# A change to a kernel

A Trainium2 kernel in raw Bass. Each change is traced through the code before it is run; then its result is given, and at the end why.

## The inputs

From the reference program:

~~~python
D_MODEL = 1024
BATCH = 1
SEQ = 256
DEPTH = 2
GRID_W = 64
CTX_LEN = 256
HEAD_DIM = 64
MIX_WIDTH = D_MODEL
A_HEADS = MIX_WIDTH // (2 * HEAD_DIM)
A_WIDTH = A_HEADS * HEAD_DIM
DECAY_LORA = 64
ICLR_LORA = 64
GATE_LORA = 128
B_HEADS = MIX_WIDTH // (2 * HEAD_DIM)
B_KV_HEADS = 2
WINDOW = 128
BLOCK = 128
C_HEADS = MIX_WIDTH // (2 * HEAD_DIM)
NA_KH = 8
NA_KW = 16
NA_QC = 16
NA_KC = 32
D_HEADS = MIX_WIDTH // (2 * HEAD_DIM)
D_KV_HEADS = 2
D_FF = 4 * D_MODEL
ROPE_BASE = 10000.0
NORM_EPS = 1e-6
GN_EPS = 64e-5
NEG_INF = -1e30
ATTN_SCALE = HEAD_DIM ** -0.5
N_EVEN = (DEPTH + 1) // 2
N_ODD = DEPTH // 2
A_IN = 3 * A_WIDTH + 2 * DECAY_LORA + 2 * ICLR_LORA + GATE_LORA
B_IN = (B_HEADS + 2 * B_KV_HEADS) * HEAD_DIM
C_IN = 3 * C_HEADS * HEAD_DIM
D_IN = (D_HEADS + 2 * D_KV_HEADS) * HEAD_DIM
EVEN_IN = A_IN + B_IN
ODD_IN = C_IN + D_IN
DEPTH_2 = 1
NSA_HEADS = 8
NSA_KV_GROUPS = 2
NSA_GROUP = NSA_HEADS // NSA_KV_GROUPS
NSA_HEAD_DIM = 64
ROPE_THETA = 500000.0
def setup_inputs(seed=0):
    out = dict(first_inputs(seed))
    for name, value in second_inputs(seed + 1).items():
        if name != "x":
            out[name + "_2"] = value
    return out
def setup_inputs(seed=0):
    import zlib
    import numpy as np
    out = dict(_drawn_inputs(seed))
    spreads = {}
    factors = {'a_w2': 8.0,
     'a_a0': 4.377,
     'a_gn_w': 3.195,
     'a_gn_b': 6.48,
     'b_sink': 8.0,
     'd_q_gain': 8.0,
     'd_k_gain': 8.0,
     'norm_mix_w_2': 4.207,
     'cmp_pe_k_2': 64.0,
     'cmp_pe_v_2': 64.0,
     'ret_gn_w_2': 8.0,
     'norm_ffn_w_2': 13.117,
     'ffn_conv_b_2': 26.881,
     'norm_final_w_2': 7.788,
     'c_rpb': 3.006}
    for name, (base, spread) in spreads.items():
        noise = np.random.default_rng([zlib.crc32(name.encode()), seed]).standard_normal(out[name].shape)
        drawn = base * np.exp(spread * noise) if base else spread * noise
        out[name] = jnp.asarray(drawn.astype(out[name].dtype))
    for name, factor in factors.items():
        out[name] = (out[name] * factor).astype(out[name].dtype)
    return out
~~~

## The kernel

This version passes the check below. Parts that the changes do not touch are left out, as marked.

~~~python
def program(nc, I, C, out):
    import math
    import concourse.bass as bass
    from concourse import mybir
    from contextlib import ExitStack
    F32, F32R = mybir.dt.float32, mybir.dt.float32r
    ALU = mybir.AluOpType
    ACT = mybir.ActivationFunctionType
    AX = mybir.AxisListType
    MUL, ADD, SUB, MAX = ALU.mult, ALU.add, ALU.subtract, ALU.max
    ctx = ExitStack()
    AREA = 53200
    WIN = []
    with ExitStack() as under:
        for i in range(AREA // 2048):
            WIN.append(under.enter_context(nc.sbuf_tensor(f"window{i}", [128, 2048], F32R)))
    arena = ctx.enter_context(nc.sbuf_tensor("arena", [128, AREA], F32))
    extra = ctx.enter_context(nc.sbuf_tensor("extra", [128, 3584], F32))
    banks = [ctx.enter_context(nc.psum_tensor(f"bank{i}", [128, 512], F32)) for i in range(8)]
    class Op:
        def __init__(self, fn, waits, compute):
            self.fn, self.waits, self.compute, self.marked, self.value = fn, waits, compute, False, 0
    class Queue:
        def __init__(self, name, chain):
            self.name, self.chain, self.ops, self.tail, self.owed = name, chain, [], None, []
            self.sem = ctx.enter_context(nc.semaphore("s_" + name))
        def add(self, fn, after=(), compute=True, place=None):
            waits = [t for t in after if t is not None]
            if place is None:
# ... lines 30 to 41 left out
            return (self, op)
        def last(self):
            return None if self.tail is None else (self, self.tail)
    PE, VE, SC, GP, SP = Queue("pe", False), Queue("ve", True), Queue("sc", True), Queue("gp", True), Queue("sp", False)
    ENG = [PE, VE, SC, GP]
    def done():
        return [q.last() for q in ENG if q.last() is not None]
    def barrier():
        t = done()
        for q in ENG:
            q.owed = [x for x in t if x[0] is not q] + q.owed
    n_sem = [0]
    def new_sem():
        n_sem[0] += 1
        return ctx.enter_context(nc.semaphore(f"s_d{n_sem[0]}"))
    def load(q, pairs, after=()):
        s = new_sem()
        for i, (dst, src) in enumerate(pairs):
            q.add(lambda e, dst=dst, src=src: e.dma_start(dst, src).then_inc(s, 16) and None,
                  after if i == 0 else (), compute=False)
        return ("dma", s, 16 * len(pairs))
    top = [0]
    def sb(*shape):
        n = 1
        for x in shape:
            n *= x
        a = arena[:, top[0]:top[0] + n]
        top[0] += n
        assert top[0] <= AREA, top[0]
        if len(shape) == 2:
            a = a.rearrange("p (a b) -> p a b", a=shape[0])
        elif len(shape) == 3:
            a = a.rearrange("p (a b c) -> p a b c", a=shape[0], b=shape[1])
        return a
    def sb_aligned(*shape):
        top[0] = (top[0] + 2047) // 2048 * 2048
        return sb(*shape)
    def rr(a, dt=None):
        c = a.offset % AREA
        span = sum((n - 1) * step for step, n in list(a.ap)[1:])
        assert c // 2048 == (c + span) // 2048 < len(WIN), (c, span)
        w = WIN[c // 2048][:, :]
        if dt is not None:
            w = w.bitcast(dt)
        ap = [list(x) for x in a.ap]
        ap[0][0] = w.ap[0][0]
        return bass.AP(tensor=w.tensor, offset=(a.offset // AREA) * 2048 + c % 2048, ap=ap)
    class Pair:
        def __init__(self, hi, lo):
            self.hi, self.lo = hi, lo
    idle = [(b, ()) for b in banks]
    def take():
        assert idle, "no bank"
        return idle.pop(0)
    def give(b, *t):
        idle.append((b, t))
    def mm(o, l, r, start=True, stop=True, after=(), skip=False):
        return PE.add(lambda e: e.matmul(o, l, r, start=start, stop=stop, skip_group_check=skip), after)
    def tr(o, i, idn, after=()):
        return PE.add(lambda e: e.transpose(o, i, idn), after)
    def act(o, i, f, after=(), **k):
        return SC.add(lambda e: e.activation(o, i, f, **k), after)
    def tt(o, a, b, op, after=(), q=VE):
        return q.add(lambda e: e.tensor_tensor(o, a, b, op), after)
    def ts(o, a, s1, s2, op0, op1=None, after=(), q=VE):
        if op1 is None:
            return q.add(lambda e: e.tensor_scalar(o, a, s1, None, op0), after)
        return q.add(lambda e: e.tensor_scalar(o, a, s1, s2, op0, op1), after)
    def stt(o, a, s, b, op0, op1, after=(), q=VE):
        return q.add(lambda e: e.scalar_tensor_tensor(out=o, in0=a, scalar=s, in1=b, op0=op0, op1=op1), after)
    def cp(o, i, after=(), q=VE):
        if q is SC:
            return act(o, i, ACT.Copy, after)
        return q.add(lambda e: e.tensor_copy(o, i), after)
    def recip(o, i, after=()):
        return VE.add(lambda e: e.reciprocal(o, i), after)
    def rmax(o, i, after=()):
        return VE.add(lambda e: e.tensor_reduce(o, i, AX.X, MAX), after)
    def zero(o, after=(), q=GP, v=0.0):
        return q.add(lambda e: e.memset(o, v), after)
    flip = [0]
    def ev(o, i, after=()):
        flip[0] ^= 1
        return cp(o, i, after, SC if flip[0] else VE)
    def split(raw, hi, lo, after, q=None):
        t = act(rr(hi), raw, ACT.Copy, after)
        return tt(rr(lo), raw, rr(hi, F32), SUB, [t], q=q or VE)
    xt_at = top[0]
    XT, XH = sb(8, 512), sb(8, 512)
    X = Pair(XH, XT)
    NSLOT = 4
    RING = [sb(2048) for _ in range(NSLOT)]
    ring_top = top[0]
    HIGH = [sb(2048) for _ in range(3)]
    high_top = top[0]
    h_at = top[0]
    H = sb(4, 1024)
    gb_at = top[0]
    GB = sb(2, 1024)
    VC = sb(512)
    MOD = [sb(48, 2), sb(48, 2)]
    DER = sb(8, 8, 2)
    SSQ = sb(4, 4)
    RS = sb(4, 4)
    DIAG = extra[:, 2048:2560].rearrange("p (a b) -> p a b", a=4)
    SV = sb(8, 32)
    arow, arow_free = [sb(256), sb(256)], [None, None]
    sel = sb(2)
    tiny = sb(64)
    ident = sb(128)
    bones = sb(128)
    JUNK = extra[:, 2560:3584]
    ring_sem = [new_sem() for _ in range(NSLOT)]
    ring_n = [0] * NSLOT
    ring_free = [()] * NSLOT
    ring_at = [0]
    live = list(range(NSLOT))
    class Slot:
        pass
    def wload(parts):
        s = live[ring_at[0] % len(live)]
        ring_at[0] += 1
        for i, (dst, src) in enumerate(parts(RING[s])):
            SP.add(lambda e, dst=dst, src=src, s=s: e.dma_start(dst, src).then_inc(ring_sem[s], 16) and None,
                   ring_free[s] if i == 0 else (), compute=False)
            ring_n[s] += 16
        w = Slot()
        w.i, w.ap, w.tok, w.high = s, RING[s], ("dma", ring_sem[s], ring_n[s]), None
        return w
    def wfree(w, t):
        ring_free[w.i] = (t,)
        if w.high is not None:
            high_free[w.high] = (t,)
    high_free, high_at = [()] * 3, [0]
    early = [None]
    def part_ways(w, n):
        i = high_at[0] % 3
        high_at[0] += 1
        raw, hi = w.ap[:, 0:n], HIGH[i][:, 0:n]
        sc, ve = early[0] or (None, None)
        t = SC.add(lambda e: e.activation(rr(hi), raw, ACT.Copy), [w.tok, *high_free[i]], place=sc)
        t = VE.add(lambda e: e.tensor_tensor(rr(raw), raw, rr(hi, F32), SUB), [t], place=ve)
        early[0] = (SC.ops[-1], VE.ops[-1])
        w.high, w.tok = i, t
        return hi
    def cols(W, c0, n, k0=0, nk=8, whole=False):
        src = W[k0 * 128:(k0 + nk) * 128, c0:c0 + n].rearrange("(k p) f -> p k f", p=128)
        w = wload(lambda r: [(r[:, 0:nk * n].rearrange("p (k f) -> p k f", k=nk), src)])
        w.v = w.ap[:, 0:nk * n].rearrange("p (k f) -> p k f", k=nk)
        if whole:
            early[0] = (SC.ops[-1], VE.ops[-1]) if VE.ops else None
        else:
            w.v = Pair(part_ways(w, nk * n).rearrange("p (k f) -> p k f", k=nk), w.v)
        w.nk = nk
        return w
    def cols_of(W, pieces, nk=8):
        tot = sum(n for _, n in pieces)
        def parts(r):
            v = r[:, 0:nk * tot].rearrange("p (k f) -> p k f", k=nk)
            at, res = 0, []
            for c0, n in pieces:
                res.append((v[:, :, at:at + n], W[0:nk * 128, c0:c0 + n].rearrange("(k p) f -> p k f", p=128)))
                at += n
            return res
# ... lines 206 to 208 left out
        w.nk = nk
        return w
    def mm3(o, l, r, start, stop, after=()):
        mm(o, rr(l[0]), rr(r[0]), start, False, after)
        mm(o, rr(l[0]), rr(r[1]), False, False)
        return mm(o, rr(l[1]), rr(r[0]), False, stop)
    def fm(w, f0, x, n, after=()):
        b, free = take()
        for k in range(w.nk):
            t = mm3(b[:, 0:n], [a[:, k, f0:f0 + 128] for a in (w.v.hi, w.v.lo)], [a[:, k, 0:n] for a in (x.hi, x.lo)],
                    k == 0, k == w.nk - 1, [w.tok, *free, *after] if k == 0 else ())
        return b, t
    def tm(w, f0, nf, x, tok, after=()):
        b, free = take()
        s = slice(tok * 128, tok * 128 + 128)
        for k in range(w.nk):
            t = mm3(b[:, 0:nf], [a[:, k, s] for a in (x.hi, x.lo)], [a[:, k, f0:f0 + nf] for a in (w.v.hi, w.v.lo)],
                    k == 0, k == w.nk - 1, [w.tok, *free, *after] if k == 0 else ())
        return b, t
    def by_tokens(w, f0, x, ntok, tmp):
        b, t = fm(w, f0, x, ntok * 128)
        t = cp(tmp[:, 0:ntok * 128], b[:, 0:ntok * 128], [t], SC)
        give(b, t)
        b, free = take()
        for k in range(ntok):
            t = tr(b[:, k * 128:k * 128 + 128], tmp[:, k * 128:k * 128 + 128], ident, [t, *free] if k == 0 else ())
        return b, t
    t_id = load(SP, [(ident, C["ident"])])
    def load_h(after=()):
        return load(SC, [(H[:, 0:2, :], I["x"][0].rearrange("(t p) d -> p t d", p=128)),
                         (H[:, 2:4, :], I["ctx"][0].rearrange("(t p) d -> p t d", p=128))], after)
    mark = top[0]
    VR = [sb(128) for _ in range(4)]
    place, row, pairs = {}, 0, []
    def vec(name, ap):
        nonlocal row
        n = ap.shape[0]
        place[name] = (row, n)
        done_ = 0
        while done_ < n:
            m = min(n - done_, 128 - row % 128)
            pairs.append((VR[row // 128][row % 128:row % 128 + m, :], ap[done_:done_ + m, :]))
            row += m
            done_ += m
    def rows(ap):
        return ap.rearrange("(n q) -> n q", q=128)
    vec("c", rows(I["c"][0]))
    vec("c_ctx", rows(I["c_ctx"]))
    t_v0 = load(SP, pairs + [(sel, C["sel"])])
    pairs = []
    for g in ("b_ada", "g_pre_mix", "g_post_mix", "g_pre_ff", "g_post_ff"):
        r, n = row, I[g].shape[1] // 128
        vec(g, I[g].rearrange("i (n q) -> (i n) q", q=128))
        for i in range(2):
            place[g + str(i)] = (r + i * n, n)
    for g in ("a_mu_prev", "a_mu_next", "a_k_k", "a_k_a", "a_gn_w", "a_gn_b"):
        vec(g, rows(I[g][0]))
    for g in ("a_w0", "a_a0"):
        vec(g, I[g][0].rearrange("d (n q) -> (d n) q", q=128))
    vec("a_r_k", I["a_r_k"][0].rearrange("(n a) q -> n (a q)", a=2))
    for g in ("norm_mix_w_2", "norm_ffn_w_2", "ffn_conv_b_2"):
        vec(g, rows(I[g][0]))
    vec("norm_final_w_2", rows(I["norm_final_w_2"]))
    vec("ffn_conv_w_2", I["ffn_conv_w_2"][0].rearrange("j (n q) -> (j n) q", q=128))
    vec("ret_gn_w_2", I["ret_gn_w_2"][0].rearrange("h (n q) -> (h n) q", q=128))
    for g in ("cmp_pe_k_2", "cmp_pe_v_2"):
        vec(g, I[g][0].rearrange("(n a) q -> n (a q)", a=2))
    for g in ("d_q_gain", "d_k_gain"):
        place[g] = (row, 1)
        for a in range(2):
            pairs.append((VR[row // 128][row % 128:row % 128 + 1, a * 64:a * 64 + 64], I[g]))
        row += 1
    assert row <= 512
    t_v = load(SC, pairs)
    t_h = load_h()
    t_bones = load(SC, [(bones, C["bones"])])
    b, free = take()
    t = tr(b[:, 0:16], VR[0][0:16, :], ident[0:16, 0:16], [t_v0, t_id, *free])
    t0 = cp(VC[:, 0:16], b[:, 0:16], [t])
    give(b, t0)
    def col(name, j=0, n=1):
        r = place[name][0]
        return VC[:, r + j:r + j + n]
    act(SV[:, :, 0], col("c", 0, 8), ACT.Silu, [t0, zero(SV, q=VE)])
    t_sv = act(SV[:, :, 1], col("c_ctx", 0, 8), ACT.Silu)
    b, free = take()
    for i in range(4):
        n = min(128, row - i * 128)
        t = tr(b[:, i * 128:i * 128 + n], VR[i][0:n, :], ident[0:n, 0:n], [t_v, *free] if i == 0 else ())
    t = cp(VC[:, 16:row], b[:, 16:row], [t])
    give(b, t)
    t_vc = t
    def modulation(i, f0=0, f1=24):
        last = None
        for s in range(f0, f1):
            w = cols(I["w_ada"][i], s * 256, 256, whole=True)
            b, free = take()
            for k in range(8):
                q = 32 * (k % 4)
                t = mm(b[q:q + 32, 0:256], SV[:, k, :], w.v[:, k, :], k < 4, k >= 4, [w.tok, t_sv, *free] if k == 0 else ())
            wfree(w, t)
            r = arow[s % 2]
            t = cp(r, b[:, 0:256], [t, arow_free[s % 2]], SC)
            give(b, t)
            if last is not None:
                turn_row(i, *last)
            last = s, t
            yield
        turn_row(i, *last)
    def turn_row(i, s, t):
        r = arow[s % 2]
        b, free = take()
        for f in range(2):
            t = mm(b[:, 2 * f:2 * f + 2], r[:, f * 128:f * 128 + 128], sel, after=[t, t_id, *free])
        arow_free[s % 2] = t
        bias = col("b_ada" + str(i), 2 * s, 2).unsqueeze(2).to_broadcast([128, 2, 2])
        t = tt(MOD[i][:, 2 * s:2 * s + 2, :], b[:, 0:4].rearrange("p (a s) -> p a s", s=2), bias, ADD, [t])
        give(b, t)
    def run(*gens):
        gens = list(gens)
        while gens:
            for g in list(gens):
                if next(g, done) is done:
                    gens.remove(g)
    def advance(gens):
        return [g for g in gens[::-1] if next(g, done) is not done][::-1]
    def staggered_(gens):
        going, gens = [], list(gens)
        while gens or going:
            if gens:
                going.append(gens.pop(0))
            going = advance(going)
            yield
    def staggered(gens):
        run(staggered_(gens))
    def slowed(g):
        for x in g:
            yield
            yield
    def by(n, g):
        for i, x in enumerate(g):
            if i % n == n - 1:
                yield x
    gain_made = []
    def gains(i, g, part, d):
        gain_made[:] = [stt(DER[:, d, :, :], MOD[i][:, part * 8:part * 8 + 8, :], 1.0,
                            col(g + str(i), 0, 8).unsqueeze(2).to_broadcast([128, 8, 2]), ADD, MUL)]
    def spread(vecs, dst, after=()):
        for half in range(2):
            b, free = take()
            for j in range(4):
                t = mm(b[:, j * 128:j * 128 + 128], vecs(half * 4 + j).to_broadcast([128, 128]), ident,
                       after=[*after, *free] if j == 0 else ())
            t = ev(dst[:, half * 512:half * 512 + 512], b[:, :], [t])
            give(b, t)
        return t
    def gate_cols(i, g, part):
        d = 4 + 2 * i + (part == 5)
        return d, tt(DER[:, d, :, :], MOD[i][:, part * 8:part * 8 + 8, :],
                     col(g + str(i), 0, 8).unsqueeze(2).to_broadcast([128, 8, 2]), MUL)
    def gate_rows(dt, streams, after):
        d, t = dt
        for s in range(streams):
            spread(lambda k: DER[:, d, k, s:s + 1], GB[:, s, :], [t, *after])
    def rstd_of(x, n, eps, k, junk, after=()):
        a, b_ = tiny[:, 4 * k:4 * k + 1], tiny[:, 4 * k + 1:4 * k + 2]
        t = act(junk, x, ACT.Square, after, accum_out=a)
        t = ts(b_, a, 1.0 / n, eps, MUL, ADD, [t])
        t = act(b_, b_, ACT.Sqrt, [t])
        return recip(tiny[:, 4 * k + 2:4 * k + 3], b_, [t]), tiny[:, 4 * k + 2:4 * k + 3]
    def turn(src, ntok, dst, gain=None, shift=None, after=(), nf=8):
        for k in range(ntok):
            for q in range(0, nf, 4):
# ... lines 382 to 404 left out
    def x_ready():
        r = x_made[-8:]
        return r
    def normed(k, gain, shift, before=None, after=()):
        t = before(k) if before else None
        yield
        t = act(JUNK, H[:, k, :], ACT.Square, [t, *after], accum_out=RS[:, k, 0:1])
        yield
        t = ts(RS[:, k, 1:2], RS[:, k, 0:1], 1.0 / 1024, 1e-6, MUL, ADD, [t])
        t = act(RS[:, k, 1:2], RS[:, k, 1:2], ACT.Sqrt, [t])
        t = recip(RS[:, k, 2:3], RS[:, k, 1:2], [t])
        t = ts(DIAG[:, k, :], ident, RS[:, k, 2:3], None, MUL, None, after)
        yield
        s, made = 0 if k < 2 else 1, []
        for q in (0, 4):
            b, free = take()
            for j in range(4):
                tp = mm(b[:, j * 128:j * 128 + 128], H[:, k, (q + j) * 128:(q + j) * 128 + 128], DIAG[:, k, :],
                        after=[t, *free] if j == 0 else ())
            for j in range(4):
                o, i, g = X.lo[:, q + j, k * 128:k * 128 + 128], b[:, j * 128:j * 128 + 128], gain(q + j, s)
                if q:
                    t1 = act(o, i, ACT.Identity, [tp, *after, *gain_made], scale=g, bias=shift(q + j, s) if shift else 0.0)
                elif shift:
                    t1 = ts(o, i, g, shift(q + j, s), MUL, ADD, [tp, *after])
                else:
                    t1 = ts(o, i, g, None, MUL, None, [tp, *after])
            give(b, t1)
            made.append(t1)
        yield
        parts = [[a[:, q:q + 4, k * 128:k * 128 + 128] for a in (X.lo, X.hi)] for q in (0, 4)]
        th = [act(rr(hi), lo, ACT.Copy, [t]) for (lo, hi), t in zip(parts, made)]
        yield
        for (lo, hi), t, q in zip(parts, th, (VE, VE)):
            x_made.append(tt(rr(lo), lo, rr(hi, F32), SUB, [t], q=q))
        yield
    def norm_turn(ntok, gain, shift, before=None, after=()):
        staggered(normed(k, gain, shift, before, after) for k in range(ntok))
        return x_ready()
    def residual(O, after=()):
        def add(k):
            t = VE.add(lambda e: e.tensor_reduce(RS[:, k, 0:1], SSQ[:, k, :], AX.X, ADD), [SC.last()])
            t = ts(RS[:, k, 1:2], RS[:, k, 0:1], 1.0 / 1024, 1e-6, MUL, ADD, [t])
            t = act(RS[:, k, 1:2], RS[:, k, 1:2], ACT.Sqrt, [t])
            t = recip(RS[:, k, 2:3], RS[:, k, 1:2], [t])
            return stt(H[:, k, :], O[:, k, :], RS[:, k, 2:3], H[:, k, :], MUL, ADD, after)
        return add
    def out_proj(parts, x, ntok, O, after, ready=None, add=False, gate=False, then=()):
        going = []
        for c in range(4):
            bs = [take() for _ in range(ntok)]
            at, tot = 0, sum(p[2] for p in parts)
            for W, k0, nk in parts:
                w = cols(W, c * 256, 256, k0, nk)
                end = c == 3 and at + nk == tot
                steps = [(k, m) for m in range(ntok) for k in range(nk)] if end else [(k, m) for k in range(nk) for m in range(ntok)]
                for k, m_ in steps:
                    b, free = bs[m_]
                    s, i = slice(m_ * 128, m_ * 128 + 128), at + k
                    dep = [w.tok, *free, *after] if k == 0 else []
                    t = mm3(b[:, 0:256], [a[:, i, s] for a in (x.hi, x.lo)], [a[:, k, :] for a in (w.v.hi, w.v.lo)],
                            i == 0, i == tot - 1, dep + (ready[i] if ready and c == 0 else []))
                    if end and k == nk - 1:
                        out_block(O, c, m_, b, t, add, gate)
                        if then:
                            going.append(then[m_])
                            going = advance(going)
                at += nk
                wfree(w, t)
            if c < 3:
                for m_ in range(ntok):
                    out_block(O, c, m_, bs[m_][0], t, add, gate)
        while going:
            going = advance(going)
    def out_block(O, c, m_, b, t, add, gate):
        s = slice(c * 256, c * 256 + 256)
        o, i, r = O[:, m_, s], b[:, 0:256], GB[:, m_ // 2, s]
        if add:
            te = tt(o, o, i, ADD, [t])
            give(b, te)
            if gate:
                te = act(JUNK[:, s], o, ACT.Square, [te], accum_out=SSQ[:, m_, c:c + 1])
                tt(o, o, r, MUL, [te])
        elif gate:
            te = act(JUNK[:, s], i, ACT.Square, [t], accum_out=SSQ[:, m_, c:c + 1])
            te = tt(o, i, r, MUL, [te])
            give(b, te)
        else:
            te = ev(o, i, [t])
            give(b, te)
    def ffn(i, ntok, xr, gain, shift):
# ... lines 496 to 498 left out
        O = sb(ntok, 1024)
        W = I["w_ff2"][i]
        gate = gate_cols(i, "g_post_ff", 5)
# ... lines 502 to 531 left out
    def attend(items, after):
        NP, NT = 4, 3
        P = [GB.rearrange("p a b -> p (a b)")[:, i * 512:i * 512 + 512] for i in range(NP)]
        PT = [extra[:, i * 512:i * 512 + 512] for i in range(NT)]
        st = sb(NP, 8)
        p_free, pt_free = [()] * NP, [()] * NT
        ready, obank = {}, [None]
# ... lines 539 to 570 left out
        def second(i):
            it = items[i]
            b, free = take()
            for x, (c0, kw, _) in enumerate(it["kts"]):
                t = tr(b[0:kw, x * 128:x * 128 + 128], P[i % NP][:, c0:c0 + kw], ident,
                       [ready[i], *free] if x == 0 else ())
            p_free[i % NP] = (t,)
            nk = len(it["kts"])
            kw = max(k for _, k, _ in it["kts"])
            t = act(PT[i % NT][0:kw, 0:nk * 128], b[0:kw, 0:nk * 128], ACT.Copy, [t, *pt_free[i % NT], *(after if i < NT else ())])
            give(b, t)
            ready[i] = t
# ... lines 583 to 606 left out
    def rotate(x, n, R, cos, sin, tmp, after, outs=None):
        b, free = take()
        t = mm(b[:, 0:n], R, x, after=[*after, *free])
        t1 = tt(tmp, b[:, 0:n], sin, MUL, [t])
        give(b, t1)
        tt(x, x, cos, MUL)
        for i, o in enumerate(outs or ()):
            s = slice(64 * i, 64 * i + 64)
            t = tt(o[s], x[s], tmp[s], ADD)
        return t if outs else tt(x, x, tmp, ADD)
    def head_sums(x, sq, n, after, scale=None):
        k = {} if scale is None else {"scale": scale}
        t = act(sq, x, ACT.Square, after, **k)
        b, free = take()
        t = mm(b[:, 0:n], bones, sq, after=[t, *free])
        return b, t
    stores = []
    at_x = lambda i: (lambda f, s: DER[:, i, f, s:s + 1], lambda f, s: MOD[i][:, f, s:s + 1])
    tiles = [normed(k, *at_x(0), after=[t_h]) for k in range(4)]
    for n in range(3):
        for g in tiles:
            next(g)
    run(modulation(0, 0, 8))
    top[0] = mark
    gains(0, "g_pre_mix", 1, 0)
    staggered(tiles)
    xr = x_ready()
    m_layer = top[0]
    OT = sb_aligned(8, 512)
    m_out = top[0]
    pA = sb(15, 512)
    m_b = top[0]
    qB, qZ = sb(4, 256), sb(8, 512)
    kB = sb(2, 512)
    vB = sb(4, 128)
    PT0 = GB[:, 0, 0:512]
# ... lines 643 to 645 left out
    t_z = zero(qZ, done())
    t_c = load(SC, [(Rx, C["Rax"]), (cosx, C["cosax"]), (sinx, C["sinax"]), (wmask, C["wmask"]),
                    (snk[0:1, :], I["b_sink"])], done())
    tt(mu0, col("a_mu_prev", 0, 15), col("a_mu_next", 0, 15), ADD)
    ts(mu0, mu0, -1.0, 1.0, MUL, ADD)
    W = I["w_in_even"][0]
# ... lines 652 to 682 left out
        t1 = ev(kB[:, g, :], b[:, :], [t])
# ... lines 684 to 688 left out
    t1 = ev(vB, b[:, :].rearrange("p (k f) -> p k f", k=4), [t])
    give(b, t1)
    b, free = take()
# ... lines 692 to 699 left out
    def b_rotate():
        t = [t_c, *done()]
        for j in range(4):
            rotate(qB[:, j, :], 256, Rx, cosx, sinx, tmp, t, [qZ[:, 2 * j + i, 0:256] for i in range(2)])
            yield
        for g in range(2):
            rotate(kB[:, g, 0:256], 256, Rx, cosx, sinx, tmp, t)
            yield
        yield from by(3, attend(items, [VE.last()]))
    items = []
    for pair in range(4):
# ... lines 711 to 719 left out
        for h in (2 * pair, 2 * pair + 1):
            po, g = 64 * (h % 2), h // 4
            for qt in range(2):
                q = qZ[:, h, 256 + qt * 128:256 + qt * 128 + 128]
                items.append(dict(
                    n=256, mms=[(q, kB[:, g, 256:512], 0, 256)],
                    sink=snkb[:, h:h + 1], po=po, oc=qt * 128, begin=True, end=True,
                    kts=[(k * 128, 128, vB[:, 2 + k, g * 64:g * 64 + 64]) for k in range(2)],
                    open=h % 2 == 0 and qt == 0, close=OT[:, 4 + pair, 256:512] if h % 2 and qt else None))
    run(a_proj(), b_rotate(), slowed(modulation(0, 8, 16)))
    barrier()
    top[0] = m_b
    CH0 = math.exp(-0.5)
    NCH = 4
    del live[1:]
    spare = [(xt_at, xt_at + 8192), (ring_top - 6144, high_top), (h_at, h_at + 4096), (gb_at, gb_at + 2048)]
    def sp(*shape):
        n = 1
        for x in shape:
            n *= x
        for i, (a0, a1) in enumerate(spare):
            if a1 - a0 >= n:
                spare[i] = (a0 + n, a1)
                keep, top[0] = top[0], a0
                r = sb(*shape)
                top[0] = keep
                return r
        return sb(*shape)
    wide = [extra[:, i * 1024:i * 1024 + 1024] for i in range(3)]
    AR = [[sp(2, 512) for _ in range(2)], [a.rearrange("p (a b) -> p a b", a=2) for a in wide[0:2]]]
    BE = [[sp(512) for _ in range(2)], [wide[2][:, 0:512], wide[2][:, 512:1024]]]
    KA = [[sp(512) for _ in range(2)] for _ in range(2)]
    ET, FF, RT = [[sp(8, 128) for _ in range(2)] for _ in range(3)]
    VB = [sp(8, 128) for _ in range(2)]
    kb, sg, cu, ex, kk = [sp(512) for _ in range(5)]
    w2s, a2s, g2s, scanm = [sp(512) for _ in range(4)]
    tri, lvl = sp(2, 2, 128), sp(2, 6, 64)
    PC = sp(2, 8)
    Zb = extra[:, 3072:3584].rearrange("p (a b c) -> p a b c", a=2, b=2)
    ka1 = sp(4)
    start = done()
    t_c = load(SP, [(w2s, I["a_w2"][0].rearrange("d l c -> (d l) c")), (a2s, I["a_a2"][0].rearrange("d l c -> (d l) c")),
                    (g2s, I["a_g2"][0]), (scanm, C["scanm"]), (lvl, C["lvl"]), (tri, C["tri"])], start)
    for a in VB:
        t_zero = zero(a, start)
    sets = []
    for _ in range(4):
        z = Slot()
        z.P, z.Q, z.T, z.TT, z.LT, z.LK, z.MB, z.MK = [sp(NCH, 128) for _ in range(8)]
        zero(z.P, start)
        z.free = [zero(z.Q)]
        sets.append(z)
    ts(ka1, col("a_k_a", 0, 4), -1.0, 1.0, MUL, ADD)
    c8 = lambda a: a.rearrange("p (c t) -> p c t", t=64)
    v4 = lambda b: b[:, :].rearrange("p (c t) -> p c t", t=128)
    twice = lambda a: a.unsqueeze(2).to_broadcast([128, NCH, 2, 64])
    two = lambda a: a.rearrange("p c (h t) -> p c h t", h=2)
    HV = [(0, 64), (64, 128)]
    def product(l, r, after):
        b, free = take()
        l, r = (x if isinstance(x, list) else [x] for x in (l, r))
        for c in range(NCH):
            for i in range(len(l)):
                t = mm(b[:, c * 128:c * 128 + 128], l[i](c), r[i](c), i == 0, i == len(l) - 1,
                       [*after, *free] if c == 0 and i == 0 else ())
        return b, t
    def turned(src, dst, after):
        b, free = take()
        for c in range(3):
            mm(b[:, c * 128:c * 128 + 128], src[:, c * 64:c * 64 + 128], ident, after=[*after, *free] if c == 0 else ())
        mm(b[0:64, 384:512], src[:, 192:256], ident)
        t = mm(b[64:128, 384:512], src[:, 0:64], ident)
        cp(dst[0:64, :, 0:64], v4(b)[0:64, :, 0:64], [t], SC)
        cp(dst[64:128, 1:4, 64:128], v4(b)[64:128, 0:3, 64:128], (), SC)
        t = cp(dst[64:128, 0, 64:128], v4(b)[64:128, 3, 64:128], (), SC)
        give(b, t)
        return t
    at_ = lambda m: (lambda c: m[:, c, :])
    def unit(z, p, d, half, prepared):
# ... lines 799 to 803 left out
        for h0, h1 in HV:
            cp(z.P[h0:h1, :, h0:h1], bev[h0:h1], [*z.free, *prepared], SC)
            cp(z.Q[h0:h1, :, h0:h1], kav[h0:h1], [*z.free, *prepared], GP)
        dep = [SC.last(), GP.last(), *prepared, *z.free]
        yield
        b, t = product(at_(z.P), at_(arv), dep)
        tl = tt(two(z.LT), twice(v4(b)[:, :, 0:64]), two(tri[:, d, 0:1, :].to_broadcast([128, NCH, 128])), MUL, [t, t_c])
        b2, t2 = product(at_(z.Q), at_(arv), dep)
        t = cp(two(z.MB), twice(v4(b)[:, :, 64:128]), [tl], SC)
        give(b, t)
        cp(two(z.LK), twice(v4(b2)[:, :, 0:64]), [t2], SC)
        t2 = cp(two(z.MK), twice(v4(b2)[:, :, 64:128]), (), SC)
        give(b2, t2)
        for m, i in ((z.LK, 0), (z.MB, 1), (z.MK, 1)):
            tm_ = tt(two(m), two(m), two(tri[:, d, i:i + 1, :].to_broadcast([128, NCH, 128])), MUL, [t2, t_c], q=GP)
        yield
        lm = lambda d_, l: lvl[:, d_, l, :].unsqueeze(1).unsqueeze(1).to_broadcast([128, NCH, 2, 64])
        idc = ident.unsqueeze(1).to_broadcast([128, NCH, 128])
        b, free = take()
        for c in range(NCH):
            t = tr(b[:, c * 128:c * 128 + 128], z.LT[:, c, :], ident, [tl, *free] if c == 0 else ())
        tt(two(z.T), two(v4(b)), lm(d, 0), MUL, [t])
        give(b, VE.last())
        tt(z.T, idc, z.T, SUB)
        tt(two(z.TT), two(z.LT), lm(1 - d, 0), MUL)
        t = tt(z.TT, idc, z.TT, SUB)
        yield
        for l in range(1, 6):
            b, t = product(at_(z.LT), at_(z.T), [t])
            t = tt(two(z.P), two(v4(b)), lm(d, l), MUL, [t])
            give(b, t)
            yield
            if l < 5:
                b, t1 = product(at_(z.TT), at_(z.P), [t])
            b2, t2 = product(at_(z.P), at_(z.TT), [t])
            if l < 5:
                t1 = tt(z.T, z.T, v4(b), SUB, [t1])
                give(b, t1)
            t = tt(z.TT, z.TT, v4(b2), SUB, [t2])
            give(b2, t)
            yield
        b, t1 = product(at_(z.LK), at_(vv), [t, tm_])
        t1 = cp(z.Q, v4(b), [t1], SC)
        give(b, t1)
        t2 = turned(ar[d][:, 0, w0:w1], z.LT, [t])
        yield
        b, t3 = product(at_(z.TT), at_(z.LT), [t2])
        t3 = act(z.P, v4(b), ACT.Copy, [t3], scale=-1.0)
        give(b, t3)
        b, t4 = product(at_(z.TT), at_(z.Q), [t1])
        t4 = act(z.T, v4(b), ACT.Copy, [t4], scale=-1.0)
        give(b, t4)
# ... lines 856 to 876 left out
        z.free = [t]
    def prepare(p, free_):
        ar, be, ka, Vbd, PN = AR[p % 2], BE[p % 2], KA[p % 2], VB[p % 2], PNs[p]
        LQ = GP if p else VE
# ... lines 881 to 935 left out
        b, free = take()
# ... lines 937 to 941 left out
    order = [[4, 5, 6, 7, 0, 1, 2, 3], [7, 6, 5, 4, 3, 2, 1, 0]]
    chains = []
    def chain(p, finished, pn):
        dep = finished
        yacc, tmp = OT[:, p, :], pA[:, p, :]
        z = [FF[d][:, order[d][0], :] for d in range(2)]
        for i in range(1, 8):
            cs = [order[d][i] for d in range(2)]
            if i < 7:
                b, free = take()
                for d in range(2):
                    t = mm(b[:, d * 128:d * 128 + 128], ET[d][:, cs[d], :], z[d], after=[*dep, *free] if d == 0 else ())
                zn = [Zb[:, i % 2, d, :] for d in range(2)]
                for d in range(2):
                    tz = stt(zn[d], b[:, d * 128:d * 128 + 128], pn[:, d, cs[d]:cs[d] + 1], FF[d][:, cs[d], :], MUL, ADD, [t])
                give(b, tz)
            b2, free2 = take()
            for d in range(2):
                t = mm(b2[:, d * 128:d * 128 + 128], z[d], RT[d][:, cs[d], :], after=[*dep, *free2] if d == 0 else ())
            chain_read[:] = [t]
            for d in range(2):
                for h0, h1 in HV:
                    y = yacc[h0:h1, cs[d] * 64:cs[d] * 64 + 64]
                    t = tt(y, y, b2[h0:h1, d * 128 + h0:d * 128 + h1], ADD, [t])
            give(b2, t)
            z, dep = zn, [tz]
            yield
        chains.pop(0)
        t_y = VE.last()
        yield
        b, free = take()
        t = mm(b[:, :], bones, yacc, after=[t_y, *free])
        t = stt(yacc, b[:, :], -1.0 / 64, yacc, MUL, ADD, [t])
        give(b, t)
        yield
        b, t = head_sums(yacc, tmp, 512, [t])
        t = ts(tmp, b[:, :], 1.0 / 64, 64e-5, MUL, ADD, [t])
        give(b, t)
        t = act(tmp, tmp, ACT.Sqrt, [t])
        yield
        recip(tmp, tmp, [t])
        tt(yacc, yacc, tmp, MUL)
        ts(yacc, yacc, col("a_gn_w", p), col("a_gn_b", p), MUL, ADD)
        tt(yacc, yacc, pA[:, 4 + p, :], ADD)
        b, free = take()
        t = mm(b[:, :], g2s[:, p * 128:p * 128 + 128], pA[:, 14, :], after=free)
        t = tt(yacc, b[:, :], yacc, MUL, [t])
        give(b, t)
    PNs = [sp(2, 8) for _ in range(4)]
    cu_read, sg_read, chain_read, prepared, pending = [], [], [], {}, []
    run(prepare(0, start))
    left = iter([(0, i) for i in range(16, 24)] + [(1, i) for i in range(24)])
    def conditions(n):
        for i, f in [x for _, x in zip(range(n), left)]:
            for t in modulation(i, f, f + 1):
                yield
                yield
    for p in range(4):
        ok = prepared[p]
        units = [unit(sets[2 * d + h], p, d, h, ok) for d in range(2) for h in range(2)]
        more = [prepare(p + 1, [*start, *ok, *([] if p == 0 else ended)])] if p < 3 else []
        run(*pending, *units, *more, conditions(8))
        chains.append(p)
        ended = done()
        pending = [chain(p, ended, PNs[p])]
    gate = gate_cols(0, "g_post_mix", 2)
    run(*pending)
    barrier()
    live.extend((1, 2, 3))
    ring_free[1:] = [tuple(done())] * 3
    high_free[:] = [tuple(done())] * 3
    was = done()
    t_h = load_h(was)
    top[0] = m_out
    OP = Pair(sb_aligned(8, 512), OT)
    early[0] = (SC.ops[-1], VE.ops[-1])
    gate_rows(gate, 2, was)
    ready = [[split(OT[:, k, :], OP.hi[:, k, :], OT[:, k, :], was)] for k in range(8)]
    O = sb(4, 1024)
    gains(0, "g_pre_ff", 4, 1)
    ff_x = lambda i, d: (lambda f, s: DER[:, d, f, s:s + 1], lambda f, s: MOD[i][:, 24 + f, s:s + 1])
    out_proj([(I["w_out"][0], 0, 8)], OP, 4, O, (), ready, gate=True,
             then=[normed(k, *ff_x(0, 1), residual(O, [t_h]), [t_h, *was]) for k in range(4)])
    xr = x_ready()
    barrier()
    top[0] = m_layer
    gains(1, "g_pre_mix", 1, 2)
    xr = ffn(0, 4, xr, lambda f, s: DER[:, 2, f, s:s + 1], lambda f, s: MOD[1][:, f, s:s + 1])
    barrier()
    top[0] = m_layer
    OT = sb_aligned(8, 256)
    m_c = top[0]
    Rx, cosx, sinx, cmask, flipm = sb(128), sb(256), sb(256), sb(256), sb(128)
    t_c = load(SC, [(Rx, C["Rax"]), (cosx, C["cosax"]), (sinx, C["sinax"]), (cmask, C["cmask"]), (flipm, C["flip"])], done())
    bias = sb(2, 8, 256)
    rp = I["c_rpb"]
    pairs = []
    for qt in range(2):
        for rq in range(2):
            for h in range(8):
                src = bass.AP(tensor=rp.tensor, offset=rp.offset + (h * 15 + 7 - (2 * qt + rq)) * 31 + 15 - 63,
                              ap=[[1, 64], [31, 4], [1, 64]])
                pairs.append((bias[rq * 64:rq * 64 + 64, qt, h, :].rearrange("p (a b) -> p a b", a=4), src))
    at_start = done()
    qC, kC, vC = sb(8, 256), sb(4, 512), sb(4, 512)
# ... lines 1047 to 1050 left out
    W = I["w_in_odd"][0]
# ... lines 1052 to 1062 left out
        t1 = ev(kD[:, g, :], b[:, :], [t])
# ... lines 1064 to 1068 left out
    t1 = ev(vD, b[:, :].rearrange("p (k f) -> p k f", k=4), [t])
# ... lines 1070 to 1102 left out
    TMP, SQ = [sb(512) for _ in range(2)], [sb(512) for _ in range(2)]
# ... lines 1104 to 1107 left out
        start, was = done(), ()
# ... lines 1109 to 1142 left out
    OP = Pair(sb_aligned(8, 256), OT)
    gate_rows(gate_cols(1, "g_post_mix", 2), 1, done())
    ready = []
    for k in range(0, 8, 2):
        ready += [[split(OT[:, k:k + 2, :], OP.hi[:, k:k + 2, :], OT[:, k:k + 2, :], ())]] * 2
    O = sb(2, 1024)
# ... lines 1149 to 1158 left out
    W = I["w_in_2"][0]
# ... lines 1160 to 1194 left out
        t1 = ev(vsw[:, k, :], b[:, 0:256], [t])
# ... lines 1196 to 1201 left out
    t1 = act(gt, b[:, 0:256].rearrange("p (k f) -> p k f", k=2)[:, :, 0:24], ACT.Sigmoid, [t])
# ... lines 1203 to 1280 left out
        ready = [t_r, t]
# ... lines 1282 to 1293 left out
    run(n_prepare(), r_proj())
    def branch(Wb, x, nk, g0, add, after, t_g=None):
        for c in range(4):
            bs = [take() for _ in range(2)]
# ... lines 1298 to 1316 left out
    Z = sb(2, 1024)
    dec, gw = sb(4, 384), sb(1024)
    t_c = load(SC, [(dec, C["dec"])], done())
    was = done()
# ... lines 1321 to 1323 left out
    ST = [sb(384) for _ in range(4)]
# ... lines 1325 to 1328 left out
        b, free = take()
# ... lines 1330 to 1369 left out
    def z_turn(c):
        b, free = take()
        for j in range(2):
            for k in range(2):
                t = tr(b[:, (2 * j + k) * 128:(2 * j + k) * 128 + 128], Z[:, k, c * 256 + j * 128:c * 256 + j * 128 + 128],
                       ident, [VE.last(), *free] if j + k == 0 else ())
        hi, lo = [a[:, 2 * c:2 * c + 2, :].rearrange("p a b -> p (a b)") for a in (zT.hi, zT.lo)]
        give(b, split(b[:, :], hi, lo, [t]))
        return [VE.last()]
    for c, _ in enumerate(branch(I["w_ret_branch_2"][0], oT, 8, 1024, True, r)):
# ... lines 1380 to 1393 left out
    U = [sb(256) for _ in range(4)]
    u_free, ready, later = [()] * 4, [], []
    def gated(j, t):
        u = U[j % 4]
        if j < 22:
            u_free[j % 4] = (act(aT.lo[:, j, :], u, ACT.Silu, [t]),)
        else:
            a, ah = aT.lo[:, j - 22, :], aT.hi[:, j - 22, :]
            ready.append([split(a, ah, a, [t])])
    W = I["w_ffn_up_2"][0]
# ... lines 1404 to 1424 left out
    W = I["w_ffn_down_2"][0]
    O = sb(2, 1024)
# ... lines 1427 to 1435 left out
    for q_ in ENG + [SP]:
        if q_.chain:
            prev = None
            for op in q_.ops:
                if op.compute:
                    if prev is not None:
                        op.waits.append((q_, prev))
                        prev.marked = True
                    prev = op
# ... lines 1445 to 1471 left out
def tables():
# ... lines 1473 to 1476 left out
    T = {"ident": np.eye(128), "bones": np.kron(np.eye(2), np.ones((64, 64)))}
    def rot(n, half, width):
        m = np.zeros((128, 128))
        for base in range(0, 128, width):
            for i in range(half):
                m[base + half + i, base + i] = -1.0
                m[base + i, base + half + i] = 1.0
        return m
# ... lines 1485 to 1504 left out
    NEG = f(-1e30)
# ... lines 1506 to 1519 left out
    L = np.zeros((128, 2, 6, 64))
# ... lines 1521 to 1537 left out
_INS = ["x", "c", "ctx", "c_ctx", "w_ada", "b_ada", "g_pre_mix", "g_post_mix", "g_pre_ff", "g_post_ff", "w_in_even",
# ... lines 1539 to 1543 left out
def kernel(**inputs):
# ... lines 1545 to 1549 left out
    arrays, I, C = {}, {}, {}
    for name in _INS:
        a = np.ascontiguousarray(inputs[name])
        arrays["in_" + name] = a
        I[name] = nc.dram_tensor("in_" + name, a.shape, mybir.dt.float32, kind="ExternalInput").ap()
    for name, a in tables().items():
        arrays["t_" + name] = a
        C[name] = nc.dram_tensor("t_" + name, a.shape, mybir.dt.float32, kind="ExternalInput").ap()
    out = nc.dram_tensor("out_0", (1, 256, 1024), mybir.dt.float32, kind="ExternalOutput").ap()
# ... lines 1559 to 1562 left out
~~~

## The check

Each version is built for the chip and then run in the instruction-level simulator with its race detector on. The run must end, and the outputs must be finite and agree with the reference within bounds. A version can fail by a data race, a semaphore race, a deadlock, NaN or inf, wrong values, a read of memory that it has not written, or a refusal by the build. The simulator fills memory that was never written with NaN and refuses most reads of bytes that still belong to an earlier tile.

## Change 1, to the kernel above

~~~diff
--- before.py
+++ after.py
@@ -254,13 +254,18 @@
         return ap.rearrange("(n q) -> n q", q=128)
     vec("c", rows(I["c"][0]))
     vec("c_ctx", rows(I["c_ctx"]))
-    t_v0 = load(SP, pairs + [(sel, C["sel"])])
-    pairs = []
-    for g in ("b_ada", "g_pre_mix", "g_post_mix", "g_pre_ff", "g_post_ff"):
+    def both(g):
         r, n = row, I[g].shape[1] // 128
         vec(g, I[g].rearrange("i (n q) -> (i n) q", q=128))
         for i in range(2):
             place[g + str(i)] = (r + i * n, n)
+    both("b_ada")
+    both("g_pre_mix")
+    t_v0 = load(SP, pairs + [(sel, C["sel"])])
+    assert row == 128
+    pairs = []
+    for g in ("g_post_mix", "g_pre_ff", "g_post_ff"):
+        both(g)
     for g in ("a_mu_prev", "a_mu_next", "a_k_k", "a_k_a", "a_gn_w", "a_gn_b"):
         vec(g, rows(I[g][0]))
     for g in ("a_w0", "a_a0"):
@@ -283,21 +288,14 @@
     t_h = load_h()
     t_bones = load(SC, [(bones, C["bones"])])
     b, free = take()
-    t = tr(b[:, 0:16], VR[0][0:16, :], ident[0:16, 0:16], [t_v0, t_id, *free])
-    t0 = cp(VC[:, 0:16], b[:, 0:16], [t])
+    t = tr(b[:, 0:128], VR[0], ident, [t_v0, t_id, *free])
+    t0 = cp(VC[:, 0:128], b[:, 0:128], [t])
     give(b, t0)
     def col(name, j=0, n=1):
         r = place[name][0]
         return VC[:, r + j:r + j + n]
     act(SV[:, :, 0], col("c", 0, 8), ACT.Silu, [t0, zero(SV, q=VE)])
     t_sv = act(SV[:, :, 1], col("c_ctx", 0, 8), ACT.Silu)
-    b, free = take()
-    for i in range(4):
-        n = min(128, row - i * 128)
-        t = tr(b[:, i * 128:i * 128 + n], VR[i][0:n, :], ident[0:n, 0:n], [t_v, *free] if i == 0 else ())
-    t = cp(VC[:, 16:row], b[:, 16:row], [t])
-    give(b, t)
-    t_vc = t
     def modulation(i, f0=0, f1=24):
         last = None
         for s in range(f0, f1):
@@ -449,7 +447,7 @@
             t = recip(RS[:, k, 2:3], RS[:, k, 1:2], [t])
             return stt(H[:, k, :], O[:, k, :], RS[:, k, 2:3], H[:, k, :], MUL, ADD, after)
         return add
-    def out_proj(parts, x, ntok, O, after, ready=None, add=False, gate=False, then=()):
+    def out_proj(parts, x, ntok, O, after, ready=None, add=False, gate=False, then=(), order=range(8)):
         going = []
         for c in range(4):
             bs = [take() for _ in range(ntok)]
@@ -457,14 +455,15 @@
             for W, k0, nk in parts:
                 w = cols(W, c * 256, 256, k0, nk)
                 end = c == 3 and at + nk == tot
-                steps = [(k, m) for m in range(ntok) for k in range(nk)] if end else [(k, m) for k in range(nk) for m in range(ntok)]
+                ks = [k for k in order if k < nk]
+                steps = [(k, m) for m in range(ntok) for k in ks] if end else [(k, m) for k in ks for m in range(ntok)]
                 for k, m_ in steps:
                     b, free = bs[m_]
                     s, i = slice(m_ * 128, m_ * 128 + 128), at + k
-                    dep = [w.tok, *free, *after] if k == 0 else []
+                    dep = [w.tok, *free, *after] if k == ks[0] else []
                     t = mm3(b[:, 0:256], [a[:, i, s] for a in (x.hi, x.lo)], [a[:, k, :] for a in (w.v.hi, w.v.lo)],
-                            i == 0, i == tot - 1, dep + (ready[i] if ready and c == 0 else []))
-                    if end and k == nk - 1:
+                            at == 0 and k == ks[0], at + nk == tot and k == ks[-1], dep + (ready[i] if ready and c == 0 else []))
+                    if end and k == ks[-1]:
                         out_block(O, c, m_, b, t, add, gate)
                         if then:
                             going.append(then[m_])
@@ -627,6 +626,12 @@
         for g in tiles:
             next(g)
     run(modulation(0, 0, 8))
+    b, free = take()
+    for i in range(1, 4):
+        n = min(128, row - i * 128)
+        t = tr(b[:, i * 128:i * 128 + n], VR[i][0:n, :], ident[0:n, 0:n], [t_v, *free] if i == 1 else ())
+    t = cp(VC[:, 128:row], b[:, 128:row], [t])
+    give(b, t)
     top[0] = mark
     gains(0, "g_pre_mix", 1, 0)
     staggered(tiles)
@@ -824,12 +829,12 @@
             t = tr(b[:, c * 128:c * 128 + 128], z.LT[:, c, :], ident, [tl, *free] if c == 0 else ())
         tt(two(z.T), two(v4(b)), lm(d, 0), MUL, [t])
         give(b, VE.last())
-        tt(z.T, idc, z.T, SUB)
+        t1 = tt(z.T, idc, z.T, SUB)
         tt(two(z.TT), two(z.LT), lm(1 - d, 0), MUL)
         t = tt(z.TT, idc, z.TT, SUB)
         yield
         for l in range(1, 6):
-            b, t = product(at_(z.LT), at_(z.T), [t])
+            b, t = product(at_(z.LT), at_(z.T), [t1])
             t = tt(two(z.P), two(v4(b)), lm(d, l), MUL, [t])
             give(b, t)
             yield
@@ -1005,22 +1010,27 @@
         ended = done()
         pending = [chain(p, ended, PNs[p])]
     gate = gate_cols(0, "g_post_mix", 2)
-    run(*pending)
-    barrier()
     live.extend((1, 2, 3))
-    ring_free[1:] = [tuple(done())] * 3
-    high_free[:] = [tuple(done())] * 3
-    was = done()
-    t_h = load_h(was)
+    ring_free[1:] = [tuple(ended)] * 3
+    high_free[:] = [tuple(ended)] * 3
+    early[0] = (SC.ops[-1], VE.ops[-1])
+    OP = Pair(XH, OT)
+    FIRST = [4, 5, 6, 7, 0, 1, 2, 3]
+    ready = {}
+    def others():
+        for k in FIRST[:7]:
+            ready[k] = [split(OT[:, k, :], OP.hi[:, k, :], OT[:, k, :], ended)]
+            yield
+    run(*pending, others())
+    ready[3] = [split(OT[:, 3, :], OP.hi[:, 3, :], OT[:, 3, :], done())]
+    was = [VE.last(), SC.last(), GP.last()]
+    t_h = load_h(done())
     top[0] = m_out
-    OP = Pair(sb_aligned(8, 512), OT)
-    early[0] = (SC.ops[-1], VE.ops[-1])
     gate_rows(gate, 2, was)
-    ready = [[split(OT[:, k, :], OP.hi[:, k, :], OT[:, k, :], was)] for k in range(8)]
     O = sb(4, 1024)
     gains(0, "g_pre_ff", 4, 1)
     ff_x = lambda i, d: (lambda f, s: DER[:, d, f, s:s + 1], lambda f, s: MOD[i][:, 24 + f, s:s + 1])
-    out_proj([(I["w_out"][0], 0, 8)], OP, 4, O, (), ready, gate=True,
+    out_proj([(I["w_out"][0], 0, 8)], OP, 4, O, (), ready, gate=True, order=FIRST,
              then=[normed(k, *ff_x(0, 1), residual(O, [t_h]), [t_h, *was]) for k in range(4)])
     xr = x_ready()
     barrier()
~~~

### Trace

1. Hunks in order.
 - Vector load: `both` moves `b_ada` and `g_pre_mix` into the first load (VR[0], `t_v0`).
 - First turn: a 128-column transpose into VC[:, 0:128]. The second turn moves after `run(modulation(0, 0, 8))` and covers VR[1..3] into VC[:, 128:row]. `t_vc` goes.
 - `out_proj`: new `order`, with start, stop, deps and block end keyed on `ks`.
 - `unit`: the first product of each level waits on `t1` instead of `t`.
 - Tail of the mixer: the ring reopens before the last chain, `OP.hi` becomes XH, and seven splits run beside `chain(3)`. `barrier()` is dropped and `was` is shorter.

2. Row count. c is 8 rows and c_ctx is 8. b_ada is 2 x 48 = 96, and g_pre_mix is 2 x 8 = 16. The sum is 128, so `assert row == 128` holds and every pair lands in VR[0]. `vec` reads the cell `pairs`, which is rebound only after the load. The full 128 x 128 transpose therefore reads bytes that `t_v0` has landed.

3. Does anything read VC columns from 128 up before the moved copy? `modulation(0, 0, 8)` uses `col("b_ada0", ...)`, columns 16 to 63. The three early steps of `normed` touch RS, JUNK and DIAG. `gains(0, "g_pre_mix", 1, 0)` uses column 112 onwards and follows on VE anyway. VR is read before `top[0] = mark` hands the space on. The moved transposes carry `t_v` at i == 1, the first trip, and one bank with its `free`. No printed line uses `t_vc`; left-out lines cannot be judged.

4. `out_proj`, default order. With nk = 8, `ks` is 0..7 and each condition reduces to the old one. With FIRST, k = 4 gets start and the waits for all four banks, and k = 3 gets stop and the `out_block`. In c == 3 each m runs 4,5,6,7,0,1,2,3 and then ends. `ready[i]` is a dict lookup with all eight keys filled. The accumulation groups stay whole.

5. `unit`. The first product reads LT (written at `tl`) and T (written at `t1`), both VE and in chain order. For l = 1, `tt(two(z.P)...)` comes later on VE than the TT subtraction, so the products that read TT wait on a token past it. For l = 2, `t1` is the T update of l = 1. The rewrite of P follows on VE the TT update, which waited on the last read of P. For l = 5, `t1` is from l = 4, the last T update. The looser wait still covers what each product reads.

6. What bytes does XH occupy while `chain(3)` runs? `XT, XH = sb(8, 512), sb(8, 512)` from 0 gives XT 0..4096 and XH 4096..8192. XH[k] is 4096 + 512k, 512 columns. The spare list starts with `(xt_at, xt_at + 8192)`, and `sp` is first fit:
 - AR[0]: 2 x 1024, 0..2048.
 - BE[0]: 2 x 512, 2048..3072.
 - KA: 4 x 512, 3072..5120.
 - ET[0]: 5120..6144. ET[1]: 6144..7168.
 - FF[0]: 7168..8192, an exact fit. FF[1] and RT go to the next spare range.
 
 So XH[2..3] is ET[0], XH[4..5] is ET[1], and XH[6..7] is FF[0]. `chain` reads exactly these: `ET[d][:, cs[d], :]` and `FF[d][:, cs[d], :]`.

7. Interleave `run(*pending, others())`.
 - Round 1: chain i = 1 issues PE reads of ET[0] chunk 5, ET[1] chunk 6 (6912..7040) and z = FF[0] chunk 4 (7680..7808), then VE reads FF[0] chunk 5. `others` then splits k = 4: a ScalarE copy into 6144..6656, which is ET[1] chunks 0..3.
 - Round 2: chain i = 2 reads ET[1] chunk 5 (6784..6912). `others` splits k = 5 into 6656..7168, which is ET[1] chunks 4..7.
 - Round 4: k = 7 writes 7680..8192, FF[0] chunks 4..7. Chain i = 4 reads ET[1] chunk 3, already overwritten by the k = 4 copy.
 - Round 7: chain i = 7, the last trip with reads of RT only; `others` splits k = 2 over ET[0] chunks 0..3.

8. Are the writes at least ordered after the reads? The copy in `split` waits on `ended`, taken before `chain(3)` was created, and on its own queue's chain. The chain issues no ScalarE work in these trips. The k = 5 copy therefore has no wait on the PE matmul of i = 1 or i = 2 that reads ET[1] chunks 6 and 5. Engines run in parallel and synchronize only through semaphores, as the Trainium skill states in its architecture overview, so the position in the program gives no order. The k = 7 copy likewise has no wait on the VE reads of FF[0] chunks 5 and 6. The `rr(hi)` window is another name for the same arena bytes.

9. Does the VE half of the split close it? That subtraction waits on the copy and holds later VE work, so from about i = 3 the PE reads follow the k = 4 copy. This orders the copy before the read, which makes ET[1] chunk 3 plainly wrong rather than racing. It never orders the k = 5 copy after the earlier PE reads, because nothing on ScalarE waits for VE or PE there. Step 8 stands.

10. Remaining places. The in-place `lo` writes to OT[4..7] and OT[0..2] leave OT[3], chain 3's `yacc`, alone. `ready[3]` waits on `done()`, so it follows the chain. Ring slots 1 to 3 reopen with `ended`, and they span 10240..16384, which includes FF[1] and RT (10240..13312). Weights fetched there by `out_proj` wait only on `ended`, while `chain(3)` reads FF[1] and RT. Those fetches sit on SP, and no printed wait ties them to the chain. This is a second unordered pair of the same kind.

11. Weighing. The vector reload, the `order` argument and the `t1` wait hold. The splits into XH overwrite ET and FF[0] under the running chain. The k = 5 copy against the PE reads of ET[1] is unordered on every schedule, and so are the ring loads against FF[1] and RT. Stale or overwritten state would also give wrong values, but the race detector should meet the unordered accesses before any comparison of outputs. The forecast is a data race.

Verdict before the run: it fails with a data race (chance of passing: 3 in 100).

### Result

The version failed with a data race.

~~~text
RaceCondition: Single-core race (core 0)
WRITE(arena) without proper synchronization with prior op READ(arena) which is PE instruction #3354, but this WRITE is only synchronized with PE instructions through #3350. The current op is SDMA packets on HWDGE queue of SP (qSPDynamicHW) engines 0,1,2,3,4,5,6,7,8,9,10,11,12,13,14,15 (#76 on engine 0).
Prior Instruction I-14999 :  PE Matmult out=[dt.float32@bank5_set+128:[[512, 128], [1, 128]]] in=[dt.float32@arena_set+13056:[[53200, 128], [1, 128]], dt.float32@arena_set+11136:[[53200, 128], [1, 128]]] start_tensor_calc=True stop_tensor_calc=True tile_size=(128, 128) tile_position=(0, 0)  update:S[s_pe]++1
Current Instruction I-186 :  SP DMACopy wait:S[s_gp]>=133 out=[dt.float32@arena_set+10240:[[53200, 128], [256, 8], [1, 256]]] in=[dt.float32@in_w_out_set+256:[[1024, 128], [131072, 8], [1, 256]]] queue=qSPDynamicHW mode=Copy oob_is_err=True cce_op=AluOpType.bypass single_packet=False ant_dge_precooked=True  update:S[s_d2]+=16
~~~

## Trying a fix

Steps 6 to 10 found it. The message meets step 10: the `in_w_out_set+256` load into `arena_set+10240` waits for `ended`, while PE #3354 reads RT[1] chunk 6 (13056) and FF[1] chunk 7 (11136). HIGH[1], HIGH[2] hold `g2s`, `PNs`; XT is free.

~~~diff
--- before.py
+++ after.py
@@ -1012,8 +1012,5 @@
     gate = gate_cols(0, "g_post_mix", 2)
     live.extend((1, 2, 3))
-    ring_free[1:] = [tuple(ended)] * 3
-    high_free[:] = [tuple(ended)] * 3
-    early[0] = (SC.ops[-1], VE.ops[-1])
-    OP = Pair(XH, OT)
+    OP = Pair(XT, OT)
     FIRST = [4, 5, 6, 7, 0, 1, 2, 3]
     ready = {}
@@ -1025,5 +1022,9 @@
     ready[3] = [split(OT[:, 3, :], OP.hi[:, 3, :], OT[:, 3, :], done())]
     was = [VE.last(), SC.last(), GP.last()]
-    t_h = load_h(done())
+    past = tuple(done())
+    ring_free[1:] = [past, past, tuple(ended)]
+    high_free[:] = [tuple(ended), past, past]
+    t_h = load_h(past)
+    early[0] = (SC.ops[-1], VE.ops[-1])
     top[0] = m_out
     gate_rows(gate, 2, was)
~~~

XT, 0..4096, holds only AR[0], BE[0] and KA[0], whose users `ended` covers, so the seven splits may run beside the chain. Ring slots 1 and 2, HIGH[1] and HIGH[2] now wait for the chain, and moving `early[0]` behind it would avoid a wait on later work if the first split took one of these. `normed` writes XT only in token blocks whose products have finished. The remaining risk is a left-out reader, or a missing edge after the dropped barrier. Chance of passing: 84 in 100.

The patched version passed the check.

The pass confirms that the splits in XT and the later reuse of ring slots 1 and 2, HIGH[1] and HIGH[2] are ordered; the patched version was not run on a chip. This cures the fault. It gives up fetching `w_out` past slot 0 beside the chain, and the early place of the first weight split. `tuple(ended)` for slot 3 and HIGH[0] buys little, since their work is issued behind the chain. No run tested each hunk alone. How `place` sets an operation into its queue is in the left-out lines 30 to 41, so the reason given for moving `early[0]` rests on them.

## Why change 1 failed

A region may be rewritten only by work that is ordered after its last reader, in this kernel through its own waits or through waits already met before it. Here `ended` predates `chain(3)`. In the earlier kernel `run(*pending)` and `barrier()` came first, and `done()` then covered the chain. A chip would be harmed too: the Trainium skill's architecture page says that engines synchronize only through semaphores, so weights could replace FF[1] before it is read.

The trace in hindsight. Step 10 decided it: "Weights fetched there by `out_proj` wait only on `ended`, while `chain(3)` reads FF[1] and RT" is the reported pair. Step 11 led instead with the k = 5 copy into ET[1], which the message does not name. That race follows from the printed code but was never reported by a run; the patched version removes it by placing `OP.hi` in XT.

Step 7, "the last trip with reads of RT only": trip 7 also reads `z`, which lies in Zb. Step 3 gives too wide a range for `modulation(0, 0, 8)`: `b_ada0` fills columns 16 to 63, but s from 0 to 7 reads `col("b_ada0", 2 * s, 2)`, which is columns 16 to 31. This does not change the step's conclusion. The arena addresses in steps 6, 7 and 10 recount correctly.

The trace did not check the high buffers. First fit puts g2s at 18944..19456, inside HIGH[1] (18432..20480), and PNs at 22292..22356, inside HIGH[2], provided that no left-out line allocates between them. `high_free` was also `ended`, while the chain still had both to read. Only the first weight split, which `early[0]` places ahead of the chain, could write there too soon. The later ones stand on the chained ScalarE queue behind the split of OT[3], which waits for the whole chain. Which buffer the first split takes depends on left-out lines, so a clash is possible but not shown. No run reported one, and the first try rules it out.

To carry over. When a barrier is dropped so that a buffer is reused beside a running stage, add up the addresses of everything that stage still reads or writes. Compare them with each region released on a token taken before the stage was issued: ring slots, high buffers and new operands alike.
